# A change to a kernel

A Trainium2 kernel in Tile. Each change is traced through the code before it is run; then its result is given, and at the end why.

## The inputs

From the reference program:

~~~python
D_MODEL = 1024
BATCH = 1
SEQ = 256
DEPTH = 2
POOL_WINDOWS = (2, 4, 8, 16)
N_POOL_GROUPS = len(POOL_WINDOWS)
POOL_WIDTH = D_MODEL // 2
POOL_GROUP = POOL_WIDTH // N_POOL_GROUPS
RET_HEADS = 4
RET_QK_DIM = 64
RET_V_DIM = 128
RET_WIDTH = RET_HEADS * RET_V_DIM
RET_CHUNK = 128
ROPE_BASE = 10000.0
AB_SPLITS = (POOL_WIDTH,
             POOL_WIDTH + RET_HEADS * RET_QK_DIM,
             POOL_WIDTH + 2 * RET_HEADS * RET_QK_DIM,
             POOL_WIDTH + 2 * RET_HEADS * RET_QK_DIM + RET_WIDTH)
AB_IN = POOL_WIDTH + 2 * RET_HEADS * RET_QK_DIM + 2 * RET_WIDTH
AB_OUT_IN = POOL_WIDTH + RET_WIDTH
HGRN_HEADS = 8
HGRN_EXPAND = 128
HGRN_FDIM = HGRN_HEADS * HGRN_EXPAND
HGRN_V_DIM = D_MODEL // HGRN_HEADS
HGRN_CHUNK = 32
C_SPLITS = (HGRN_FDIM, 2 * HGRN_FDIM, 2 * HGRN_FDIM + D_MODEL)
C_IN = 2 * HGRN_FDIM + 2 * D_MODEL
PEER_HEADS = 8
PEER_NKEYS = 128
PEER_EXPERTS = PEER_NKEYS * PEER_NKEYS
PEER_KEY_DIM = 256
PEER_HALF = PEER_KEY_DIM // 2
def setup_inputs(seed=0):
    out = dict(first_inputs(seed))
    for name, value in second_inputs(seed + 1).items():
        if name != "x":
            out[name + "_2"] = value
    return out
def setup_inputs(seed=0):
    import zlib
    import numpy as np
    out = dict(_drawn_inputs(seed))
    spreads = {}
    factors = {'pool_scale': 3.306, 'ret_norm_g': 3.698, 'hgrn_norm_g': 4.118}
    for name, (base, spread) in spreads.items():
        noise = np.random.default_rng([zlib.crc32(name.encode()), seed]).standard_normal(out[name].shape)
        drawn = base * np.exp(spread * noise) if base else spread * noise
        out[name] = jnp.asarray(drawn.astype(out[name].dtype))
    for name, factor in factors.items():
        out[name] = (out[name] * factor).astype(out[name].dtype)
    return out
~~~

## The kernel

This version passes the check below. Parts that the changes do not touch are left out, as marked.

~~~python
import math
from contextlib import ExitStack
import numpy as np
import concourse.bass as bass
import concourse.tile as tile
from concourse import mybir
from concourse.masks import make_identity
from concourse._compat import with_exitstack
F32 = mybir.dt.float32
F32R = mybir.dt.float32r
F16 = mybir.dt.float16
U32 = mybir.dt.uint32
AF = mybir.ActivationFunctionType
ALU = mybir.AluOpType
AX = mybir.AxisListType.X
P = 128
T = 256
NT = 2
D = 1024
KT = D // P
META = 16
L = META + T
NCHUNK = 64
HEADS = 8
TOPK = 16
ALPHA = 4 ** 0.25
LN_EPS = 1e-5
EPS = 1e-6
LOWEST = -3.0e38
TG = 8
GSCALE = 1024.0
URGENT = 400
POOL_EVERY = 3
TAIL = 3
BG_TOP = 1250
BG_GATE = 1250
class Kern:
    def __init__(self, ctx, tc, a):
        self.tc, self.nc, self.a = tc, tc.nc, a
        pool = lambda name, bufs, **kw: ctx.enter_context(tc.tile_pool(name=name, bufs=bufs, **kw))
        self.const = pool("const", 1)
        self.slots = pool("slots", 4)
        self.ring = pool("ring", 2)
        self.xt = pool("xt", 1)
        self.res = pool("res", 1)
        self.ohp = pool("ohp", 2)
        self.small = pool("small", 2)
        self.dram = pool("dram", 2, space=bass.MemoryType.DRAM)
        self.pacc = pool("pacc", 2, space=bass.MemoryType.PSUM)
        self.pmm = pool("pmm", 4, space=bass.MemoryType.PSUM)
        self.queue = []
        nc = self.nc
        self.ident = self.const.tile([P, P], F32, name="ident")
        make_identity(nc, self.ident)
        self.eps_ln = self.const.tile([P, 1], F32, name="eps_ln")
        nc.vector.memset(self.eps_ln, LN_EPS)
        self.eps_rms = self.const.tile([P, 1], F32, name="eps_rms")
        nc.vector.memset(self.eps_rms, EPS)
    def tables(self):
        nc = self.nc
        self.iota_exp = self.const.tile([P, P, TG], F16, name="iota_exp")
        self.iota16 = self.const.tile([P, TOPK], F32, name="iota16")
        nc.gpsimd.dma_start(out=self.iota16, in_=self.a["c_iota"][0:TOPK].partition_broadcast(P))
        ior = self.small.tile([P, P], F32, name="ior", bufs=1)
        nc.gpsimd.dma_start(out=ior, in_=self.a["c_iota"].partition_broadcast(P))
        nc.gpsimd.tensor_copy(self.iota_exp, ior.unsqueeze(2).to_broadcast([P, P, TG]))
    def mm(self):
        return self.pmm.tile([P, 512], F32, tag="mm", name="mm")
    def acc(self):
        return self.pacc.tile([P, 1024], F32, tag="acc", name="acc")
    def slot(self):
        return Carve(self.slots.tile([P, 8192], F32, tag="slot", name="slot"))
    def xsplit_tiles(self):
        xh = self.xt.tile([P, KT, L], F32R, tag="xh", name="xh")
        xl = self.xt.tile([P, KT, L], F32R, tag="xl", name="xl")
        return xh, xl
    def tick(self):
        for g in list(self.queue):
            if next(g, self) is self:
                self.queue.remove(g)
    def drain(self):
        while self.queue:
            self.tick()
    def paced(self, work, budget):
        credit = 0.0
        while True:
            credit += budget
            with self.tc.issue_after(self.last.ins):
                while credit > 0:
                    c = next(work, self)
                    if c is self:
                        return
                    if not c:
                        credit = 0.0
                        break
                    credit -= c
            yield
    def split(self, hi, lo, src, scale=None):
        nc = self.nc
        if scale is None:
            nc.scalar.copy(hi, src)
            return nc.vector.tensor_sub(lo, src, hi)
        else:
            nc.scalar.activation(hi, src, AF.Copy, scale=scale)
            return nc.vector.scalar_tensor_tensor(lo, src, scale, hi.bitcast(F32), op0=ALU.mult, op1=ALU.subtract)
    def feed(self, plan):
        self.pool_every = 0
        def pieces():
            n = 0
            for dram in plan:
                for c in range(dram.shape[0]):
                    r = self.ring.tile([P, 1024], F32, tag="raw", name="raw", bufs=4)
                    hi = self.ring.tile([P, 1024], F32R, tag="hi", name="hi", bufs=3)
                    lo = self.ring.tile([P, 1024], F32R, tag="lo", name="lo", bufs=3)
                    self.nc.sync.dma_start(out=r, in_=dram[c])
                    n += 1
                    if self.pool_every and n % self.pool_every == 0:
                        self.nc.scalar.copy(hi, r)
                        self.nc.gpsimd.tensor_sub(lo, r, hi)
                    else:
                        self.last = self.split(hi, lo, r)
                    yield hi, lo
        self.pieces = pieces()
        self.ahead = []
        self.look(2)
    def look(self, n, after=None):
        with ExitStack() as st:
            if after is not None:
                st.enter_context(self.tc.issue_after(after.ins))
            while len(self.ahead) < n:
                self.ahead.append(next(self.pieces, None))
    def wsplit(self, k=None):
        self.ahead.append(next(self.pieces, None))
        t = self.ahead.pop(0)
        return t if k is None else tuple(x.rearrange("p (k n) -> p k n", k=k) for x in t)
    def to_dmajor(self, xh, xl, src, off, rows, scale_cols=None):
        nc = self.nc
        n = src.shape[-1] // P
        per = min(512 // rows, n)
        last = None
        for k0 in range(0, n, per):
            ps = self.mm()
            m = min(per, n - k0)
            for i in range(m):
                k = k0 + i
                nc.tensor.transpose(ps[:, i * rows:(i + 1) * rows], src[:, k * P:(k + 1) * P],
                                    self.ident[:rows, :rows])
            if scale_cols is None:
                v = ps[:, :m * rows].rearrange("p (k t) -> p k t", k=m)
                last = self.split(xh[:, k0:k0 + m, off:off + rows], xl[:, k0:k0 + m, off:off + rows], v)
            else:
                for i in range(m):
                    k = k0 + i
                    last = self.split(xh[:, k, off:off + rows], xl[:, k, off:off + rows],
                                      ps[:, i * rows:(i + 1) * rows], scale=scale_cols[:, k:k + 1])
        return last
    def mm3(self, out, lhs, rhs, first, last):
        (ah, al), (bh, bl) = lhs, rhs
        nc = self.nc
        nc.tensor.matmul(out, ah, bh, start=first, stop=False)
        nc.tensor.matmul(out, ah, bl, start=False, stop=False)
        nc.tensor.matmul(out, al, bh, start=False, stop=last)
    def bcast_row(self, out, dram_row):
        self.nc.gpsimd.dma_start(out=out, in_=dram_row.partition_broadcast(P))
    def rstd(self, out, var, eps, scale=1.0):
        nc = self.nc
        nc.scalar.activation(out, var, AF.Sqrt, bias=eps[:out.shape[0]], scale=scale)
        nc.vector.reciprocal(out, out)
    def preload_sqrt(self):
        t = self.small.tile([P, 1], F32, name="warm")
        self.tc.keep_in_program_order(self.nc.scalar.activation(t, self.eps_ln, AF.Sqrt))
    def moments(self, src, rows=P):
        nc = self.nc
        st = self.small.tile([P, 2, 6], F32, name="st")
        for i in range(2):
            nc.vector.bn_stats(out=st[:rows, i], in_=src[:, i * 512:(i + 1) * 512])
        mv = self.small.tile([P, 2], F32, name="mv")
        nc.vector.bn_aggr(out=mv[:rows], in_=st[:rows].rearrange("p a b -> p (a b)"))
        return mv
    def layer_norm(self, h, pre, gb, x=None, then=None):
        nc = self.nc
        last = None
        with self.tc.high_priority(URGENT):
            for tb in range(NT):
                src = h[:, tb]
                st = self.small.tile([P, 2, 6], F32, name="st")
                for i in range(2):
                    e = slice(i * 512, (i + 1) * 512)
                    nc.vector.scalar_tensor_tensor(src[:, e], src[:, e], ALPHA, pre[tb][:, e],
                                                   op0=ALU.mult, op1=ALU.add)
                    nc.vector.bn_stats(out=st[:, i], in_=src[:, e])
                mv = self.small.tile([P, 2], F32, name="mv")
                nc.vector.bn_aggr(out=mv, in_=st.rearrange("p a b -> p (a b)"))
                rs = self.small.tile([P, 1], F32, name="rs")
                self.rstd(rs, mv[:, 1:2], self.eps_ln)
                for i in range(2):
                    e = slice(i * 512, (i + 1) * 512)
                    nc.vector.scalar_tensor_tensor(h[:, tb, e], src[:, e], mv[:, 0:1], gb[:, 0, e],
                                                   op0=ALU.subtract, op1=ALU.mult)
                    nc.vector.scalar_tensor_tensor(h[:, tb, e], h[:, tb, e], rs, gb[:, 1, e],
                                                   op0=ALU.mult, op1=ALU.add)
                    if x:
                        last = self.to_dmajor(x[0][:, 4 * i:], x[1][:, 4 * i:], h[:, tb, e], META + tb * P, P)
                if then:
                    last = then(tb)
        if last:
            self.look(2, last)
    def rms_norm(self, h, row, n, x, tb):
        nc = self.nc
        ss = self.small.tile([P, 2], F32, name="ss2")
        for i in range(2):
            e = slice(i * 512, (i + 1) * 512)
            nc.scalar.activation(n[:, tb, e], h[:, tb, e], AF.Square, accum_out=ss[:, i:i + 1])
        rs = self.small.tile([P, 1], F32, name="rs")
        nc.vector.tensor_add(rs, ss[:, 0:1], ss[:, 1:2])
        self.rstd(rs, rs, self.eps_rms, scale=1.0 / D)
        for i in range(2):
            e = slice(i * 512, (i + 1) * 512)
            nc.vector.scalar_tensor_tensor(n[:, tb, e], h[:, tb, e], rs, row[:, e], op0=ALU.mult, op1=ALU.mult)
            if x:
                last = self.to_dmajor(x[0][:, 4 * i:], x[1][:, 4 * i:], n[:, tb, e], META + tb * P, P)
        return last if x else None
    def rms_scale(self, src, rows=P):
        nc = self.nc
        mv = self.moments(src, rows)
        rs = self.small.tile([P, 1], F32, name="rs")
        nc.vector.scalar_tensor_tensor(rs[:rows], mv[:rows, 0:1], mv[:rows, 0:1], mv[:rows, 1:2],
                                       op0=ALU.mult, op1=ALU.add)
        self.rstd(rs[:rows], rs[:rows], self.eps_rms)
        return rs
    def load_rows(self, w, *rows):
        t = w.take([len(rows), D])
        for i, r in enumerate(rows):
            self.bcast_row(t[:, i], r)
        return t
    def spill(self, h):
        d = self.dram.tile([P, NT, D], F32, tag="h", name="hd")
        self.nc.gpsimd.dma_start(out=d, in_=h)
        return d
    def reload(self, w, d):
        h = w.take([NT, D])
        self.nc.gpsimd.dma_start(out=h, in_=d)
        return h
    def opening(self, groups):
        n = [len(g[1]) for g in groups]
        at = [0] * len(groups)
        for part in range(3):
            for i, (out, terms) in enumerate(groups):
                for a, b, p in terms:
                    if p == part:
                        self.nc.tensor.matmul(out, a, b, start=at[i] == 0, stop=at[i] == n[i] - 1)
                        at[i] += 1
    def first_tok(self, xh, xl):
# ... lines 254 to 256 left out
        for tb in range(NT):
            t = slice(META + tb * P, META + (tb + 1) * P)
            terms = []
            for k in range(KT):
                hi, lo = (w[:, k % 4] for w in ws[k // 4])
                terms += [(xh[:, k, t], hi, 0), (xl[:, k, t], hi, 1), (xh[:, k, t], lo, 2)]
            groups.append((ps[tb], terms))
        self.opening(groups)
        self.tick()
        self.tick()
        return ps
    def first_dm(self, xh, xl, off):
        groups = []
        for _ in range(2):
            hi, lo = self.wsplit(KT)
            terms = []
            for k in range(KT):
                terms += [(hi[:, k], xh[:, k, off:], 0), (hi[:, k], xl[:, k, off:], 1), (lo[:, k], xh[:, k, off:], 2)]
            groups.append((self.mm()[:, :L - off], terms))
        self.opening(groups)
        self.tick()
        self.tick()
        return [g[0] for g in groups]
    def proj_tok(self, xh, xl):
        ps = [self.mm()[:, :256] for _ in range(NT)]
        for kk in range(0, KT, 4):
            hi, lo = self.wsplit(4)
            for tb in range(NT):
                t = slice(META + tb * P, META + (tb + 1) * P)
                for i in range(4):
                    k = kk + i
                    self.mm3(ps[tb], (xh[:, k, t], xl[:, k, t]), (hi[:, i], lo[:, i]), k == 0, k == KT - 1)
            self.tick()
        return ps
    def proj_dm(self, xh, xl, off):
        hi, lo = self.wsplit(KT)
        ps = self.mm()[:, :L - off]
        for k in range(KT):
            self.mm3(ps, (hi[:, k], lo[:, k]), (xh[:, k, off:], xl[:, k, off:]), k == 0, k == KT - 1)
        self.tick()
        return ps
    def out_rows(self, n, y, accs, after=lambda k: None):
        def row(yk, w, tb, m, k):
            t, e = slice(tb * P, (tb + 1) * P), slice(m * 512, (m + 1) * 512)
            self.mm3(accs[tb][:, e], (yk[0][:, t], yk[1][:, t]), (w[0][:, e], w[1][:, e]), k == 0, k == n - 1)
        nxt = y(0)
        for k in range(n - TAIL):
            cur, nxt = nxt, y(k + 1)
            w = self.wsplit()
            for tb in range(NT):
                for m in range(2):
                    row(cur, w, tb, m, k)
            self.tick()
            after(k)
        ys = [nxt] + [y(k) for k in range(n - TAIL + 1, n)]
        self.look(TAIL)
        ws = [self.ahead.pop(0) for _ in range(TAIL)]
        for tb in range(NT):
            for m in range(2):
                for i in range(TAIL):
                    row(ys[i], ws[i], tb, m, n - TAIL + i)
    def peer(self, xh, xl, keys, late):
        nc = self.nc
        sc = self.slot()
        ks = self.slot()
        keysT = ks.take([HEADS, 2, P])
        nc.sync.dma_start(out=keysT, in_=keys)
        qsb = [ks.take([2, T]) for _ in range(2)]
        dec = ks.take([NT, 3, P])
        ku = ks.take([NT, 2, P]).bitcast(U32)
        it = ks.take([NT, HEADS * TOPK]).bitcast(F16).rearrange("p b (h i k) -> p b h i k", h=HEADS, i=2)
        eq = ks.take([NT, P * TOPK // 2]).bitcast(F16).rearrange("p b (s k) -> p b s k", k=TOPK)
        S = sc.take([HEADS, NT, 2, P])
        V = sc.take([NT, HEADS, 2, TOPK])
        I = sc.take([NT, HEADS, 2, TOPK]).bitcast(U32)
        best = sc.take([NT, HEADS, TOPK])
        pos = sc.take([NT, HEADS, TOPK]).bitcast(U32)
        work = sc.take([NT, 2, P])
        cand = sc.take([NT, TOPK, TOPK])
        trs = self.res.tile([P, 4, T], F16, tag="trs", name="trs")
        def top16(vals, idx, src, wk):
            n = 340 if src.shape[-1] > P else 210
            nc.vector.max(out=vals[:, 0:8], in_=src)
            yield n
            nc.vector.max_index(out=idx[:, 0:8], in_max=vals[:, 0:8], in_values=src)
            yield n
            nc.vector.match_replace(out=wk, in_to_replace=vals[:, 0:8], in_values=src, imm_value=LOWEST)
            yield n
            nc.vector.max(out=vals[:, 8:16], in_=wk)
            yield n
            nc.vector.max_index(out=idx[:, 8:16], in_max=vals[:, 8:16], in_values=wk)
            yield n
        def abreast(gens):
            while gens:
                for g in list(gens):
                    c = next(g, self)
                    if c is self:
                        gens.remove(g)
                    else:
                        yield c
        def retrieve(h):
            yield from abreast([top16(V[:, tb, h, p], I[:, tb, h, p], S[:, h, tb, p], work[:, tb, p])
                                for tb in range(NT) for p in range(2)])
            for tb in range(NT):
                nc.vector.tensor_add(cand[:, tb], V[:, tb, h, 0].unsqueeze(2).to_broadcast([P, TOPK, TOPK]),
                                     V[:, tb, h, 1].unsqueeze(1).to_broadcast([P, TOPK, TOPK]))
                yield 340
            yield from abreast([top16(best[:, tb, h], pos[:, tb, h], cand[:, tb].rearrange("p a b -> p (a b)"),
                                      work[:, tb].rearrange("p a b -> p (a b)")) for tb in range(NT)])
        def finish(tb):
            f, kt, eqt, itt = dec[:, tb], ku[:, tb], eq[:, tb], it[:, tb]
            g = f[:, 2].rearrange("p (h k) -> p h k", h=HEADS)
            sm = self.small.tile([P, HEADS, 1], F32, tag="sm", name="sm")
            nc.vector.tensor_sub(g, best[:, tb], best[:, tb, :, 0:1].to_broadcast([P, HEADS, TOPK]))
            nc.scalar.activation(g, g, AF.Exp)
            pf = pos[:, tb].rearrange("p h k -> p (h k)")
# ... lines 373 to 378 left out
            for p in range(2):
                e4 = eqt.rearrange("p (h s) k -> p h s k", h=HEADS)
                for i in range(2):
                    s = slice(i * 64, (i + 1) * 64)
                    nc.vector.tensor_tensor(eqt[:, s], f[:, p, s].unsqueeze(2).to_broadcast([P, 64, TOPK]),
                                            self.iota16.unsqueeze(1).to_broadcast([P, 64, TOPK]), op=ALU.is_equal)
                    yield 1150
                    hs = slice(i * 4, (i + 1) * 4)
                    nc.vector.tensor_tensor(e4[:, hs], e4[:, hs],
                                            itt[:, hs, p].unsqueeze(2).to_broadcast([P, 4, TOPK, TOPK]), op=ALU.mult)
                    yield 600
                    nc.vector.tensor_reduce(out=f[:, p, s].unsqueeze(2), in_=eqt[:, s], axis=AX, op=ALU.add)
                    yield 1150
            nc.vector.tensor_reduce(out=sm, in_=g, axis=AX, op=ALU.add)
            nc.vector.reciprocal(sm, sm)
            nc.vector.tensor_scalar_mul(sm, sm, GSCALE)
            nc.vector.tensor_mul(g, g, sm.to_broadcast([P, HEADS, TOPK]))
            yield 800
            yield 0
# ... lines 398 to 400 left out
            c = slice(tb * P, (tb + 1) * P)
            nc.scalar.copy(trs[:, 0:2, c], ps[:, :256].rearrange("p (i t) -> p i t", i=2))
            gt = ps[:, 256:384]
            nc.vector.tensor_copy(trs[:, 2, c], gt)
            nc.vector.tensor_sub(trs[:, 3, c], gt, trs[:, 2, c])
            yield 500
        ready = []
        def retrieval():
            for h in range(HEADS):
                while len(ready) <= h:
                    yield 0
                yield from retrieve(h)
            yield from abreast([finish(0), finish(1)])
        def similar(h, q):
            qs = qsb[h % 2]
            for i in range(2):
                nc.scalar.copy(qs[:, i], q[i])
            yield
            s = self.mm().rearrange("p (t i n) -> p t i n", t=NT, i=2)
            for tb in range(NT):
                for p in range(2):
                    nc.tensor.matmul(s[:, tb, p], qs[:, p, tb * P:(tb + 1) * P], keysT[:, h, p], start=True, stop=True)
            nc.scalar.copy(S[:, h], s)
            ready.append(h)
        def product():
            ps = self.mm().rearrange("p (i t) -> p i t", i=2)
            for i in range(2):
                hi, lo = self.wsplit(KT)
                for k in range(KT):
                    self.mm3(ps[:, i], (hi[:, k], lo[:, k]), (xh[:, k, META:], xl[:, k, META:]), k == 0, k == KT - 1)
                self.tick()
            return ps
        self.queue.append(self.paced(retrieval(), BG_TOP))
        for h in range(HEADS):
            if h == 0:
                q = self.first_dm(xh, xl, META)
            else:
                q = product()
                q = [q[:, 0], q[:, 1]]
            self.queue.append(similar(h, q))
        act = [None] * 4
        half = NCHUNK // 2
        def scores(c):
            q, j = divmod(2 * c, 32)
            if j == 0:
                act[q] = self.slot().take([32, T])
            ps = product()
            nc.scalar.activation(act[q][:, j:j + 2], ps, AF.Gelu)
        def onehots(hf, tg):
            ts = slice(tg * TG, (tg + 1) * TG)
            oh2 = self.ohp.tile([P, P, TG], F16, tag="oh2", name="oh2")
            oh1 = self.ohp.tile([P, 64, TG], F16, tag="oh1", name="oh1", bufs=1)
            nc.vector.tensor_tensor(oh1, self.iota_exp[:, hf * 64:(hf + 1) * 64],
                                    trs[:, 0, ts].unsqueeze(1).to_broadcast([P, 64, TG]), op=ALU.is_equal)
            nc.vector.tensor_tensor(oh2, self.iota_exp, trs[:, 1, ts].unsqueeze(1).to_broadcast([P, P, TG]),
                                    op=ALU.is_equal)
            gs = []
            for i in range(2):
                g = self.ohp.tile([P, 64, TG], F16, tag=f"g{i}", name="g")
                nc.vector.tensor_tensor(g, oh1, trs[:, 2 + i, ts].unsqueeze(1).to_broadcast([P, 64, TG]), op=ALU.mult)
                gs.append(g)
            return ts, oh2, gs
        def apply(hf, ts, oh2, gs):
            G = self.mm().rearrange("p (t j) -> p t j", t=TG)
            for t in range(TG):
                for i in range(2):
                    nc.tensor.matmul(G[:, t], oh2[:, :, t], gs[i][:, :, t], start=i == 0, stop=i == 1)
            for q in range(2):
                v = act[2 * hf + q][:, :, ts].rearrange("p j t -> p t j")
                nc.vector.scalar_tensor_tensor(v, G[:, :, q * 32:(q + 1) * 32], 1.0 / GSCALE, v,
                                               op0=ALU.mult, op1=ALU.mult)
        def gates(hf):
            last = None
            for tg in range(T // TG + 1):
                cur = onehots(hf, tg) if tg < T // TG else None
                yield 1700
                if last:
                    apply(hf, *last)
                    yield 700
                last = cur
        def coef(e):
            q, j = divmod(e, 32)
            ch = self.ring.tile([P, T], F32R, tag="ch", name="ch", bufs=3)
            cl = self.ring.tile([P, T], F32R, tag="cl", name="cl", bufs=3)
            self.split(ch, cl, act[q][:, j])
            return ch, cl
        for c in range(half):
            scores(c)
        self.drain()
        self.queue.append(self.paced(gates(0), BG_GATE))
        for c in range(half, NCHUNK):
            scores(c)
        self.drain()
        self.queue.append(self.paced(gates(1), BG_GATE))
        accs = [self.acc() for _ in range(NT)]
        def after(e):
            if e == NCHUNK - 3:
                self.drain()
            if e == 40:
                self.queue.append(late(accs))
            if e == 2 * NCHUNK - 8:
                self.preload_sqrt()
        self.out_rows(2 * NCHUNK, coef, accs, after)
        return accs
    def mixer_ab(self, xh, xl):
        nc, a = self.nc, self.a
        A, B, Y = self.slot(), self.slot(), self.slot()
# ... lines 508 to 524 left out
        def rotate(dst, ps, tb):
            hv = lambda t: t.rearrange("p (h e i) -> p h e i", h=4, e=2)
            t = tmp[:, tb]
            for e in range(2):
                nc.vector.tensor_mul(hv(t)[:, :, e], hv(ps)[:, :, 1 - e],
                                     rot[:, 1, tb, e * 32:(e + 1) * 32].unsqueeze(1).to_broadcast([P, 4, 32]))
            d = dst.rearrange("p (h i) -> p h i", h=4)
            nc.vector.tensor_mul(d, ps.rearrange("p (h i) -> p h i", h=4),
                                 rot[:, 0, tb].unsqueeze(1).to_broadcast([P, 4, 64]))
            nc.vector.tensor_add(dst, dst, t)
        def retention():
# ... lines 536 to 559 left out
            for tb in range(NT):
                o = oa[:, tb * 512:(tb + 1) * 512]
                for h in range(4):
                    e = slice(h * P, (h + 1) * P)
                    if tb == 0:
                        nc.tensor.matmul(o[:, e], sc[:, h, :P], v[:, 0, e], start=True, stop=True)
                    else:
                        nc.tensor.matmul(o[:, e], sc[:, h, P:T], v[:, 0, e], start=True, stop=False)
                        nc.tensor.matmul(o[:, e], sc[:, h, T:], v[:, 1, e], start=False, stop=True)
                yield
                st = self.small.tile([P, 4, 6], F32, name="hst")
                mv = self.small.tile([P, 4, 2], F32, name="hmv")
                rs = self.small.tile([P, 4, 1], F32, name="hrs")
# ... lines 573 to 577 left out
                for h in range(4):
                    e = slice(h * P, (h + 1) * P)
                    nc.vector.tensor_scalar(yb[:, tb, e], o[:, e], mv[:, h, 0:1], rs[:, h],
                                            op0=ALU.subtract, op1=ALU.mult)
        def pooling():
            while len(done) < 6:
# ... lines 584 to 615 left out
        for tb in range(NT):
            nc.vector.tensor_mul(yb[:, tb], yb[:, tb], sg[:, tb])
        def after(k):
            if k == 0:
                for tb in range(NT):
                    self.to_dmajor(yt[:, 0, 4:], yt[:, 1, 4:], yb[:, tb], tb * P, P, scale_cols=col[:, 4:])
                self.preload_sqrt()
        self.out_rows(KT, lambda k: (yt[:, 0, k], yt[:, 1, k]), accs, after)
        return accs
    def lower_bounds(self, lo_b):
        nc = self.nc
        c = self.small.tile([P, 4, KT], F32, name="lbc", bufs=1)
# ... lines 628 to 644 left out
        d = self.dram.tile([2, D], F32, tag="lb", name="lb")
# ... lines 646 to 648 left out
    def mixer_c(self, xh, xl, lo_b, w):
        nc, a = self.nc, self.a
        A, C, S = self.slot(), self.slot(), self.slot()
# ... lines 652 to 672 left out
        stt = self.small.tile([P, NT, HEADS, 6], F32, name="cst", bufs=1)
        mv = self.small.tile([P, NT, HEADS, 2], F32, name="cmv", bufs=1)
        ss = self.small.tile([P, NT, HEADS, 1], F32, name="css", bufs=1)
# ... lines 676 to 747 left out
        def state_lane(odd):
            for hd in range(odd, HEADS, 2):
                while got["i"] <= hd // 2 or got.get("k", 0) <= 2 * (hd // 4) + 1:
                    yield
                yield from states(hd)
                yield
                got["s", odd] = hd + 1
        def attend_lane(odd):
            for hd in range(odd, HEADS, 2):
                while got["q"] <= hd or got.get(("s", hd % 2), 0) <= hd or got.get("k", 0) <= hd // 2:
                    yield
                yield from attend(hd)
        self.queue += [decays(), state_lane(0), state_lane(1), attend_lane(0), attend_lane(1)]
        for c in range(4):
            ps = self.proj_tok(xh, xl) if c else self.first_tok(xh, xl)
            n = slice(c * 256, (c + 1) * 256)
            for tb in range(NT):
# ... lines 765 to 767 left out
                nc.vector.tensor_add(ft, ft, lo_b[:, 0, n])
                nc.vector.tensor_scalar(ktok[:, tb, n], ft, -1.0, 1.0, op0=ALU.mult, op1=ALU.add)
            got["f"] += 1
        for c in range(4):
# ... lines 772 to 791 left out
        def y(hd):
            e = slice(hd * P, (hd + 1) * P)
            ps = self.mm()[:, :T]
            for tb in range(NT):
                nc.vector.scalar_tensor_tensor(sg[:, tb, e], os[tb][:, e], ss[:, tb, hd], sg[:, tb, e],
                                               op0=ALU.mult, op1=ALU.mult)
                nc.tensor.transpose(ps[:, tb * P:(tb + 1) * P], sg[:, tb, e], self.ident)
            self.split(yh[:, hd, META:], yl[:, hd, META:], ps, scale=col[:, hd:hd + 1])
# ... lines 800 to 804 left out
    def mixer_ssd(self, xh, xl):
        nc, a = self.nc, self.a
        H, G, W = 24, 4, 384
        A, B, C, E = self.slot(), self.slot(), self.slot(), self.slot()
# ... lines 809 to 820 left out
        cw = C.take([20, 5])
        sw = C.take([4, 3])
        col = C.take([12])
        cvr = [E.take([L]) for _ in range(2)]
        xst = [E.take([L]) for _ in range(2)]
        am = E.take([2, 6, P])
        Mt = E.take([2, 6, P])
        cbm = E.take([2, P])
        yo = E.take([2, W])
        row = E.take([3, H])
        dtm = E.take([3, H])
        av = E.take([3, H])
        ea = E.take([NT, H])
        ds = E.take([2, H])
        tot = E.take([H])
        sp = E.take([4, 3 * H])
        ones = E.take([P])
        wdt = E.take([KT, H])
        wdt2 = [self.ring.tile([P, T], F32R, tag=t, name=t, bufs=3)[:, :KT * H].rearrange("p (k n) -> p k n", k=KT)
                for t in ("ch", "cl")]
        scx = E.take([4, L])
        dtd = E.take([L])
        for t, n in ((tri, "c_tri"), (cw, "conv_w"), (sw, "conv_sc"), (col, "ssd_col"), (wdt, "w_dt")):
            nc.scalar.dma_start(out=t, in_=a[n])
        for i, n in enumerate(("dt_bias_2", "a_log_2", "d_skip_2")):
            self.bcast_row(row[:, i], a[n][0])
        nc.gpsimd.memset(ones, 1.0)
        nc.gpsimd.memset(sp, 0.0)
        le, gt = tri[:, 0], tri[:, 1]
        sl = [slice(0, META), slice(META, META + P), slice(META + P, L)]
        rows = [META, P, P]
        got = {"x": 0, "dt": 0, "z": 0, "u0": 0, "u1": 0, "s": 0}
        def steps():
            self.split(*wdt2, wdt)
            yield
            yield
            ps = self.mm()[:H, :L]
            for k in range(KT):
                self.mm3(ps, (wdt2[0][:, k], wdt2[1][:, k]), (xh[:, k], xl[:, k]), k == 0, k == KT - 1)
            nc.scalar.copy(dtd[:H], ps)
            yield
# ... lines 862 to 864 left out
            for b in range(3):
                nc.vector.tensor_add(sp[:rows[b], 0, b * H:(b + 1) * H], ps[:rows[b], b * H:(b + 1) * H], row[:rows[b], 0])
            yield
            x_, e_, z_, w_ = (sp[:, i] for i in range(4))
            nc.vector.tensor_single_scalar(e_, x_, -1.0, op=ALU.mult)
            nc.vector.tensor_tensor(e_, e_, x_, op=ALU.min)
            nc.scalar.activation(e_, e_, AF.Exp)
            nc.scalar.activation(row[:, 1], row[:, 1], AF.Exp)
            yield
            nc.vector.tensor_single_scalar(z_, e_, 2.0, op=ALU.add)
            nc.vector.reciprocal(z_, z_)
            nc.vector.tensor_mul(z_, z_, e_)
            nc.vector.tensor_mul(w_, z_, z_)
            nc.vector.tensor_scalar(e_, w_, 1.0 / 17, 1.0 / 15, op0=ALU.mult, op1=ALU.add)
            yield
            for d in (13, 11, 9, 7, 5, 3, 1):
# ... lines 881 to 886 left out
            dtf = dtm.rearrange("p b h -> p (b h)")
            nc.vector.scalar_tensor_tensor(dtf, e_, 2.0, x_, op0=ALU.mult, op1=ALU.add)
            nc.vector.scalar_tensor_tensor(av, dtm, -1.0, row[:, 1].unsqueeze(1).to_broadcast([P, 3, H]),
                                           op0=ALU.mult, op1=ALU.mult)
            yield
            ps = self.mm()
# ... lines 893 to 902 left out
        def heads(t):
            return t.rearrange("p (h i) -> p h i", i=64)
        def per_head(t, n):
            return t.unsqueeze(2).to_broadcast([t.shape[0], n, 64])
        def turn(m, x):
            yield
# ... lines 909 to 913 left out
            if m < 4:
                e = slice(m * P, (m + 1) * P)
                nc.scalar.copy(Bt[:, 1:, e], ptv)
                nc.scalar.copy(Bt[:META, 0, e], pt[:META, T:T + P])
            else:
                e = slice((m - 8) * P, (m - 7) * P)
                nc.scalar.copy(xs[:, :, e], ptv)
                nc.scalar.copy(xsm[:META, e], pt[:META, T:T + P])
                got["x"] += 1
        def prepare(g):
# ... lines 924 to 927 left out
            for tb in range(NT):
                nc.gpsimd.tensor_mul(heads(y[:, tb, e]), heads(xs[:, tb, e]), per_head(row[:, 2, hs], 6))
            yield
            for tb in range(NT):
# ... lines 932 to 971 left out
        def prepare_lane():
            for g in range(G):
                while got["x"] < 3 * (g + 1) or not got["dt"]:
                    yield
                yield from prepare(g)
        def lane(tb):
            for g in range(G):
                while got["s"] <= g:
                    yield
                yield from unit(g, tb)
                got[f"u{tb}"] = g + 1
        rs = self.small.tile([P, NT, G, 1], F32, name="grs", bufs=1)
        mv = self.small.tile([P, NT, G, 2], F32, name="gmv", bufs=1)
        st = self.small.tile([P, NT, G, 6], F32, name="gst", bufs=1)
# ... lines 986 to 1040 left out
        for tb in range(NT):
# ... lines 1042 to 1044 left out
        def after(k):
            if k == 0:
                for tb in range(NT):
                    self.to_dmajor(yt[:, 0], yt[:, 1], y[:, tb, D:], tb * P, P, scale_cols=col[:, 8:])
                for j in range(4):
                    self.split(yt[:, 0, 4 + j], yt[:, 1, 4 + j], scx[:, j, META:])
                self.preload_sqrt()
        self.out_rows(2 * KT, lambda k: (yh[:, k, META:], yl[:, k, META:]) if k < KT else (yt[:, 0, k - KT], yt[:, 1, k - KT]),
                      accs, after)
        return accs
class Carve:
    def __init__(self, t):
        self.t, self.at = t, 0
    def take(self, shape):
        n = math.prod(shape)
        assert self.at + n <= 8192, (self.at, n)
        v = self.t[:, self.at:self.at + n]
        self.at += n
        if len(shape) == 1:
            return v
        names = "abcd"[:len(shape)]
        pat = f"p ({' '.join(names)}) -> p {' '.join(names)}"
        return v.rearrange(pat, **dict(zip(names, shape)))
def cols_k(w):
    n = w.shape[1] // P
    return np.ascontiguousarray(w.reshape(KT, P, n, P).transpose(2, 1, 0, 3)).reshape(n, P, D)
def halves_k(w):
    n = w.shape[1] // 256
    return np.ascontiguousarray(w.reshape(2, 4, P, n, 256).transpose(3, 0, 2, 1, 4)).reshape(2 * n, P, D)
def rows_k(w):
    return np.ascontiguousarray(w).reshape(-1, P, D)
def keys_t(k):
    return np.ascontiguousarray(k.transpose(3, 0, 1, 2))
def shape_constants():
# ... lines 1079 to 1081 left out
    inv = f32(1.0) / (f32(10000.0) ** np.linspace(0.0, 1.0, 32, dtype=f32))
    ang = t.astype(f32)[:, None] * inv[None, :].astype(f32)
    cos, sin = np.cos(ang).astype(f32), np.sin(ang).astype(f32)
    rot = np.stack([np.concatenate([cos, cos], 1), np.concatenate([-sin, sin], 1)])
    lg = np.log1p(-np.exp2(-5.0 - np.arange(4.0)))
    diff = t[None, :] - i[:, None]
    dec = np.where(diff[:, None] >= 0, 0.125 * np.exp(lg[None, :, None] * np.maximum(diff[:, None], 0)), 0.0)
    band = []
    for w in (2, 4, 8, 16):
        s, u = t[:, None], t[None, :]
        m = np.where((u >= s) & (u - s < w), 1.0 / np.minimum(u + 1, w), 0.0) - (u == s)
        band.append(np.concatenate([m[:P], m[P:, P:]], axis=1))
    same = i[:, None] // 32 == i[None, :] // 32
    le, gt = i[:, None] <= i[None, :], i[:, None] > i[None, :]
    return {
        "c_iota": i.astype(f32),
# ... lines 1098 to 1101 left out
        "c_bgt": (same & gt).astype(f32),
        "c_cm": (i[:, None] // 32 == np.arange(4)[None, :]).astype(f32),
        "c_tri": np.stack([le, gt], axis=1).astype(f32),
    }
def columns(x):
    return np.ascontiguousarray(x.reshape(-1, P).T)
def layouts(i):
# ... lines 1109 to 1116 left out
    order = cat([np.arange(1536, 2560), np.arange(1536)])
    cw = cat([cw, cb[None]])[:, order]
    out = dict(shape_constants())
    out.update(
# ... lines 1121 to 1123 left out
        ab_col=columns(cat([i["pool_scale"][0], i["ret_norm_g"][0]])),
        ab_out=rows_k(i["ab_w_out"][0]),
        c_fi=halves_k(c[:, 1024:3072]),
        c_q=cols_k(c[:, :1024]),
        c_g=halves_k(c[:, 3072:]),
        hgrn_lb=i["hgrn_lb"],
        c_col=columns(i["hgrn_norm_g"][0]),
        c_out=rows_k(i["c_w_out"][0]),
        ln_g=i["ln_g"], ln_b=i["ln_b"],
        meta=i["meta_tokens_2"],
        g_mix_2=i["g_mix_2"], g_ffn_2=i["g_ffn_2"],
        ssd_in=cols_k(cat([xbc[:, order], scc, scx, scb], axis=1)),
        ssd_z=halves_k(z),
        w_dt=np.ascontiguousarray(dt.reshape(KT, P, 24).transpose(1, 0, 2)),
        conv_w=np.ascontiguousarray(cw.reshape(5, 20, P).transpose(2, 1, 0)),
        conv_sc=np.ascontiguousarray(i["conv_sc_w_2"][0].reshape(3, 4, P).transpose(2, 1, 0)),
        dt_bias_2=i["dt_bias_2"], a_log_2=i["a_log_2"], d_skip_2=i["d_skip_2"],
        ssd_col=columns(i["ssd_norm_w_2"][0]),
        ssd_out=rows_k(i["w_out_2"][0]),
        g_final_2=i["g_final_2"],
    )
    tabs = [(i["peer_w_q"][l], i["peer_sub_keys"][l], i["peer_u"][l], i["peer_v"][l]) for l in range(2)]
    tabs.append((i["w_q_2"][0], i["sub_keys_2"][0], i["expert_u_2"][0], i["expert_v_2"][0]))
    for l, (wq, keys, u, v) in enumerate(tabs):
        out[f"wq{l}"], out[f"keys{l}"] = cols_k(wq), keys_t(keys)
        out[f"ut{l}"], out[f"vt{l}"] = cols_k(u.T), rows_k(v)
    return out
PLAN = ("ab_in ab_out wq0 ut0 vt0 c_fi c_q c_g c_out wq1 ut1 vt1 ssd_in ssd_z ssd_out wq2 ut2 vt2").split()
@with_exitstack
def build(ctx, tc, a, out):
    nc = tc.nc
    K = Kern(ctx, tc, a)
    w = K.slot()
    h = w.take([NT, D])
    for tb in range(NT):
        for i in range(2):
            e = slice(i * 512, (i + 1) * 512)
            nc.sync.dma_start(out=h[:, tb, e], in_=a["x"][tb * P:(tb + 1) * P, e])
    x = K.xsplit_tiles()
    for tb in range(NT):
        K.to_dmajor(*x, h[:, tb], META + tb * P, P)
    K.feed([a[n] for n in PLAN])
    K.tables()
    gb = K.load_rows(w, a["ln_g"][0, 0], a["ln_b"][0, 0])
    pre = K.mixer_ab(*x)
    x = K.xsplit_tiles()
    K.layer_norm(h, pre, gb, x)
    hd = K.spill(h)
    kept = {}
    def before_c(accs):
        w = kept["w"] = K.slot()
        kept["gb"] = K.load_rows(w, a["ln_g"][0, 1], a["ln_b"][0, 1])
        kept["lb"] = w.take([2, D])
        kept["h"] = K.reload(w, hd)
        yield from K.lower_bounds(kept["lb"])
    pre = K.peer(*x, a["keys0"], before_c)
    w, h = kept["w"], kept["h"]
    x = K.xsplit_tiles()
    K.layer_norm(h, pre, kept["gb"], x)
    pre = K.mixer_c(*x, kept["lb"], w)
# ... lines 1184 to 1189 left out
    def before_ssd(accs):
        w = kept["w"] = K.slot()
        kept["gb"] = K.load_rows(w, a["ln_g"][1, 1], a["ln_b"][1, 1])
        row = kept["row"] = K.load_rows(w, a["g_mix_2"][0])
        mt = kept["n"] = w.take([NT, D])
        mt = mt[:, 0]
# ... lines 1196 to 1200 left out
        rs = K.rms_scale(mt[:META], META)
        nc.vector.scalar_tensor_tensor(mt[:META], mt[:META], rs[:META], row[:META, 0], op0=ALU.mult, op1=ALU.mult)
        yield
        ps = K.mm()
# ... lines 1205 to 1207 left out
    pre = K.peer(*x, a["keys1"], before_ssd)
    h = kept["h"]
    x = K.xsplit_tiles()
    K.split(x[0][:, :, :META], x[1][:, :, :META], kept["mT"])
    n = kept["n"]
    K.layer_norm(h, pre, kept["gb"], then=lambda tb: K.rms_norm(h, kept["row"][:, 0], n, x, tb))
    hd = K.spill(h)
    pre = K.mixer_ssd(*x)
    w = K.slot()
    row = K.load_rows(w, a["g_ffn_2"][0])
    h = K.reload(w, hd)
    n = w.take([NT, D])
    x = K.xsplit_tiles()
    with tc.high_priority(URGENT):
        for tb in range(NT):
            for i in range(2):
                e = slice(i * 512, (i + 1) * 512)
                nc.vector.tensor_add(h[:, tb, e], h[:, tb, e], pre[tb][:, e])
            last = K.rms_norm(h, row[:, 0], n, x, tb)
    K.look(2, last)
    hd = K.spill(h)
    def before_end(accs):
        w = kept["w"] = K.slot()
        kept["row"] = K.load_rows(w, a["g_final_2"])
        kept["h"] = K.reload(w, hd)
        yield
    pre = K.peer(*x, a["keys2"], before_end)
    h, row = kept["h"], kept["row"]
    n = kept["w"].take([NT, D])
    for tb in range(NT):
        for i in range(2):
            e = slice(i * 512, (i + 1) * 512)
            nc.vector.tensor_add(h[:, tb, e], h[:, tb, e], pre[tb][:, e])
        K.rms_norm(h, row[:, 0], n, None, tb)
        for i in range(2):
            e = slice(i * 512, (i + 1) * 512)
            nc.sync.dma_start(out=out[tb * P:(tb + 1) * P, e], in_=n[:, tb, e])
def kernel(**inputs):
    import concourse.bacc as bacc
    from concourse.bass_utils import run_bass_kernel_spmd
    nc = bacc.Bacc("TRN2", target_bir_lowering=False, num_devices=1)
    arrays = layouts(inputs)
    a = {k: nc.dram_tensor(k, v.shape, mybir.dt.from_np(v.dtype), kind="ExternalInput").ap()
         for k, v in arrays.items()}
    out = nc.dram_tensor("out", (T, D), F32, kind="ExternalOutput").ap()
    with tile.TileContext(nc) as tc:
        build(tc, a, out)
    r = run_bass_kernel_spmd(nc, [arrays], core_ids=[0])
    return np.asarray(r.results[0]["out"]).reshape(1, T, D)
~~~

## The check

Each version is built for the chip and then run in the instruction-level simulator with its race detector on. The run must end, and the outputs must be finite and agree with the reference within bounds. A version can fail by a data race, a semaphore race, a deadlock, NaN or inf, wrong values, a read of memory that it has not written, or a refusal by the build. The simulator fills memory that was never written with NaN and refuses most reads of bytes that still belong to an earlier tile. Tile gives a tile its slot at its first write; tiles of one tag take their slots in the order in which the code first writes them, while other ready work may be reordered; a deadlock over slots is found when the kernel is built.

## Change 1, to the kernel above

~~~diff
--- before.py
+++ after.py
@@ -31,7 +31,7 @@
 GSCALE = 1024.0
 URGENT = 400
 POOL_EVERY = 3
-TAIL = 3
+TAIL = 4
 BG_TOP = 1250
 BG_GATE = 1250
 class Kern:
@@ -107,11 +107,17 @@
         self.pool_every = 0
         def pieces():
             n = 0
-            for dram in plan:
+            for dram, ends in plan:
                 for c in range(dram.shape[0]):
                     r = self.ring.tile([P, 1024], F32, tag="raw", name="raw", bufs=4)
-                    hi = self.ring.tile([P, 1024], F32R, tag="hi", name="hi", bufs=3)
-                    lo = self.ring.tile([P, 1024], F32R, tag="lo", name="lo", bufs=3)
+                    i = c - (dram.shape[0] - TAIL)
+                    if ends and i >= 0:
+                        if i == 0:
+                            tail = self.slot().take([TAIL, 2, 1024]).bitcast(F32R)
+                        hi, lo = tail[:, i, 0], tail[:, i, 1]
+                    else:
+                        hi = self.ring.tile([P, 1024], F32R, tag="hi", name="hi", bufs=3)
+                        lo = self.ring.tile([P, 1024], F32R, tag="lo", name="lo", bufs=3)
                     self.nc.sync.dma_start(out=r, in_=dram[c])
                     n += 1
                     if self.pool_every and n % self.pool_every == 0:
@@ -130,7 +136,7 @@
             while len(self.ahead) < n:
                 self.ahead.append(next(self.pieces, None))
     def wsplit(self, k=None):
-        self.ahead.append(next(self.pieces, None))
+        self.look(3)
         t = self.ahead.pop(0)
         return t if k is None else tuple(x.rearrange("p (k n) -> p k n", k=k) for x in t)
     def to_dmajor(self, xh, xl, src, off, rows, scale_cols=None):
@@ -203,8 +209,6 @@
                         last = self.to_dmajor(x[0][:, 4 * i:], x[1][:, 4 * i:], h[:, tb, e], META + tb * P, P)
                 if then:
                     last = then(tb)
-        if last:
-            self.look(2, last)
     def rms_norm(self, h, row, n, x, tb):
         nc = self.nc
         ss = self.small.tile([P, 2], F32, name="ss2")
@@ -309,7 +313,7 @@
             self.tick()
             after(k)
         ys = [nxt] + [y(k) for k in range(n - TAIL + 1, n)]
-        self.look(TAIL)
+        self.look(TAIL + 3)
         ws = [self.ahead.pop(0) for _ in range(TAIL)]
         for tb in range(NT):
             for m in range(2):
@@ -317,8 +321,8 @@
                     row(ys[i], ws[i], tb, m, n - TAIL + i)
     def peer(self, xh, xl, keys, late):
         nc = self.nc
+        ks = self.slot()
         sc = self.slot()
-        ks = self.slot()
         keysT = ks.take([HEADS, 2, P])
         nc.sync.dma_start(out=keysT, in_=keys)
         qsb = [ks.take([2, T]) for _ in range(2)]
@@ -1149,6 +1153,7 @@
         out[f"ut{l}"], out[f"vt{l}"] = cols_k(u.T), rows_k(v)
     return out
 PLAN = ("ab_in ab_out wq0 ut0 vt0 c_fi c_q c_g c_out wq1 ut1 vt1 ssd_in ssd_z ssd_out wq2 ut2 vt2").split()
+ENDS = ("ab_out", "vt0", "c_out", "vt1", "ssd_out", "vt2")
 @with_exitstack
 def build(ctx, tc, a, out):
     nc = tc.nc
@@ -1162,7 +1167,7 @@
     x = K.xsplit_tiles()
     for tb in range(NT):
         K.to_dmajor(*x, h[:, tb], META + tb * P, P)
-    K.feed([a[n] for n in PLAN])
+    K.feed([(a[n], n in ENDS) for n in PLAN])
     K.tables()
     gb = K.load_rows(w, a["ln_g"][0, 0], a["ln_b"][0, 0])
     pre = K.mixer_ab(*x)
@@ -1223,8 +1228,7 @@
             for i in range(2):
                 e = slice(i * 512, (i + 1) * 512)
                 nc.vector.tensor_add(h[:, tb, e], h[:, tb, e], pre[tb][:, e])
-            last = K.rms_norm(h, row[:, 0], n, x, tb)
-    K.look(2, last)
+            K.rms_norm(h, row[:, 0], n, x, tb)
     hd = K.spill(h)
     def before_end(accs):
         w = kept["w"] = K.slot()
~~~

### Trace

1. The hunks, in order.
- `TAIL` goes from 3 to 4. It sets the loop bound, `ys`, `ws` and chunk indices in `out_rows`.
- `pieces()` takes pairs `(dram, ends)`. The last four chunks of an output matrix go to a tile of tag `slot` instead of tags `hi`/`lo`.
- `wsplit` calls `self.look(3)` in place of one append.
- `layer_norm` loses `self.look(2, last)`.
- `out_rows` uses `look(TAIL + 3)`.
- `peer` swaps the two `self.slot()` calls.
- `ENDS` is new, and `feed` receives pairs.
- The closing `K.look(2, last)` before peer 2 goes.

2. Shapes of the new tile. `take([TAIL, 2, 1024])` is 4·2·1024 = 8192 words, and the assert permits `at + n <= 8192`. `tail[:, i, 0]` is [P, 1024] in F32R, as a ring tile is. It is written by `nc.scalar.copy(hi, src)` and `nc.vector.tensor_sub(lo, src, hi)`, or on a pooled turn by `gpsimd.tensor_sub`, all in SBUF. The `slots` pool keeps its four buffers, so SBUF does not grow.

3. Is `tail` bound before use, and do chunk counts agree? `ab_out` has 8 chunks, so i = 0 at c = 4. `vt` has 16384/128 = 128, so i = 0 at c = 124. `ssd_out` has 16 by `out_rows(2 * KT, ...)`, so c = 12. Each matrix passes i = 0 first, and `i >= 0` selects exactly the four chunks that `ws` pops. `k` runs 0..n-5, then n-4..n-1, so every accumulation step occurs once, with `start` at 0 and `stop` at n-1.

4. Count of `ahead`. `feed` leaves 2. Each `wsplit` fills to 3 and pops to 2, as the old append did. At the end of a loop 2 are left; `look(7)` makes 7 and four pops leave 3. The next `wsplit` finds 3, adds none and pops one. The order of chunks is kept. After `vt2` the generator gives None three times, and nothing pops them.
   For `first_tok`-like use, two chunks are held and two are ahead: four ring tiles over three buffers. The fourth waits for matmuls that do not need it.

5. Can the tail get a slot in the peer? In order of first write: `ks`, `sc`, `act[0..3]`, then `w` from `late`, then the tail. `late` is queued at e = 40, when coefficients 0..31 from `act[0]` are already coded, so `w` can take that slot. Chunk 124 is pulled at k = 122. `act[1]` is last read for e = 63, and `gates(1)` is drained at e = 61. The tail takes `act[1]`'s slot without depending on later work. Swapping the calls in `peer` changes nothing: a slot is given at first write, and `keysT` was already written ahead of `S`.

6. Can `mixer_ab` supply one? Live there: `w` (h, gb), A, B, Y. At k = 2 chunk 4 is pulled, so five tiles share four slots. The tail matmuls read `yt`, one 4-D view and thus within one slot. `yb` and `col` are last used by `after(0)`, coded before the pull. With `w` and `yt` held, two of the four can be released without the tail. The takes are partly left out; this holds for any placement of them.

7. `mixer_c`: `w`, A, C, S are live, and the pull is again at k = 2 if its left-out call uses eight chunks. Only `yh` and `yl` feed the tail rows, at most two slots. `sg`, `col` and `os` end with `y(7)`, which does not read the tail, so it stays ready. At least one slot returns. The `after` of this call is left out and cannot be judged; in the printed calls `preload_sqrt` sits at k = 0 or 120, before the pull, so its fixed program position does not trap the needed work.

8. `mixer_ssd`: A, B, C, E fill the pool after the spilled `w`. `yh` is read only for k < 8; `yt` serves k = 8..15. The pull comes at k = 10. `y`, `col`, `scx` end in `after(0)`. Slots other than `yt`'s can return.

9. Is any paced work tied behind a tail split? `issue_after(self.last.ins)` orders background vector work after the newest split. If a tail split waited for that work, a cycle would arise. `gates(1)` is drained at e = 61, while tail splits begin at 122. `late` is not paced, and the mixers' printed queues use plain generators. That path closes at `if e == NCHUNK - 3: self.drain()`.

10. `coef` against the longer tail. `ch` and `cl` have `bufs=3`, but `ys` now holds coefficients 124..127, four tiles. The fourth needs the slot of 124, whose last reader is `row(ys[0], ws[0], 1, 1, 124)`. In code that row stands after `row(ys[3], ws[3], 0, 0, 127)`, which needs the fourth tile. Is it a cycle?

11. Follow the dependences. `row` for 124 at (tb, m) = (1, 1) writes `accs[1][:, 512:1024]`, 2 KiB and a bank of its own. Its predecessors there are k ≤ 123. It reads `ys[0]` and `ws[0]`, both available. It has no data edge from the row of 127 at (0, 0), which writes another bank. Only code order within TensorE puts one before the other, and Tile may move ready work ahead of blocked work. So rows of 124 can run for all four banks, its `ch`/`cl` are released, and coefficient 127 is written. Within one bank the order 124, 125, 126, 127 stays. If the build held TensorE to code order here, it would be a deadlock; nothing in the code requires that order.
   In the mixers `ys` are views, not new `ch`/`cl` tiles, so the count does not arise.

12. Raw and ring tiles near the end. Four raw buffers may hold the four tail chunks while the slot is awaited; the next matrix's chunks then wait for those splits. The tail rows do not depend on the next chunks. Chunks 121..123 in `hi`/`lo` are released by ordinary rows.

13. Removed `look` calls. Besides pulling two chunks ahead, they gave only issue order after a vector instruction; data waits come from Tile's tracking of each tile. `last` in `layer_norm` is now unused, and `rms_norm` still returns it harmlessly. Read-after-write on `tail` is tracked as on any tile, so no race opens.

14. Weighing. No wrong index, unwritten read or illegal operand was found. The riskiest place is the fourth `ch`/`cl` tile over three buffers, closed by the separate banks of `row`'s `accs[tb][:, e]`, which leave 124's rows ready. Next is the fifth `slot` tile in `mixer_c`, partly hidden. The forecast is a pass, with a build-time deadlock as the main alternative.

Verdict before the run: it passes the check (chance of passing: 66 in 100).

### Result

The version deadlocked.

~~~text
DeadlockException: Deadlock detected!
Tile ch_10367 (needed by I-10369, InstTensorCopy from kernel.py::101) is waiting for a slot of tag 'ch' (without tag= or offset=, a tile's tag is its name) of pool 'ring' (bufs=3); all of that tag's slots are held by ch_10339, ch_10359, ch_10363.
Tile hi_10519 (needed by I-10522, InstTensorCopy from kernel.py::101) is waiting for a slot of tag 'hi' (without tag= or offset=, a tile's tag is its name) of pool 'ring' (bufs=3); all of that tag's slots are held by hi_10380, hi_10386, hi_10392.
Tile raw_10682 (needed by I-10685, InstDMACopy from kernel.py::121) is waiting for a slot of tag 'raw' (without tag= or offset=, a tile's tag is its name) of pool 'ring' (bufs=4); all of that tag's slots are held by raw_10518, raw_10582, raw_10612, raw_10652.
If the tiles on a line above must be live at the same time, raise bufs= for their tag or give some of them another tag.
  line 1257, in kernel: with tile.TileContext(nc) as tc:
~~~

## Why change 1 failed

Another version passed the same check. Against the failing version:

~~~diff
--- before.py
+++ after.py
@@ -453,16 +453,15 @@
         def onehots(hf, tg):
             ts = slice(tg * TG, (tg + 1) * TG)
             oh2 = self.ohp.tile([P, P, TG], F16, tag="oh2", name="oh2")
-            oh1 = self.ohp.tile([P, 64, TG], F16, tag="oh1", name="oh1", bufs=1)
+            gs = [self.ohp.tile([P, 64, TG], F16, tag=f"g{i}", name="g") for i in range(2)]
+            oh1 = gs[0]
             nc.vector.tensor_tensor(oh1, self.iota_exp[:, hf * 64:(hf + 1) * 64],
                                     trs[:, 0, ts].unsqueeze(1).to_broadcast([P, 64, TG]), op=ALU.is_equal)
             nc.vector.tensor_tensor(oh2, self.iota_exp, trs[:, 1, ts].unsqueeze(1).to_broadcast([P, P, TG]),
                                     op=ALU.is_equal)
-            gs = []
-            for i in range(2):
-                g = self.ohp.tile([P, 64, TG], F16, tag=f"g{i}", name="g")
-                nc.vector.tensor_tensor(g, oh1, trs[:, 2 + i, ts].unsqueeze(1).to_broadcast([P, 64, TG]), op=ALU.mult)
-                gs.append(g)
+            for i in (1, 0):
+                nc.vector.tensor_tensor(gs[i], oh1, trs[:, 2 + i, ts].unsqueeze(1).to_broadcast([P, 64, TG]),
+                                        op=ALU.mult)
             return ts, oh2, gs
         def apply(hf, ts, oh2, gs):
             G = self.mm().rearrange("p (t j) -> p t j", t=TG)
@@ -484,8 +483,8 @@
                 last = cur
         def coef(e):
             q, j = divmod(e, 32)
-            ch = self.ring.tile([P, T], F32R, tag="ch", name="ch", bufs=3)
-            cl = self.ring.tile([P, T], F32R, tag="cl", name="cl", bufs=3)
+            ch = self.ring.tile([P, T], F32R, tag="ch", name="ch", bufs=4)
+            cl = self.ring.tile([P, T], F32R, tag="cl", name="cl", bufs=4)
             self.split(ch, cl, act[q][:, j])
             return ch, cl
         for c in range(half):
@@ -840,7 +839,7 @@
         sp = E.take([4, 3 * H])
         ones = E.take([P])
         wdt = E.take([KT, H])
-        wdt2 = [self.ring.tile([P, T], F32R, tag=t, name=t, bufs=3)[:, :KT * H].rearrange("p (k n) -> p k n", k=KT)
+        wdt2 = [self.ring.tile([P, T], F32R, tag=t, name=t, bufs=4)[:, :KT * H].rearrange("p (k n) -> p k n", k=KT)
                 for t in ("ch", "cl")]
         scx = E.take([4, L])
         dtd = E.take([L])
~~~

The message's first `Tile` line shows the fault. Tag `ch` has `bufs=3`, held by ch_10339, ch_10359 and ch_10363, while ch_10367 waits. Likely these are coefficients 124, 125, 126 and 127 of one peer. `cur, nxt = nxt, y(k + 1)` makes 124 at k = 123, and `ys = [nxt] + [y(k) for k in range(n - TAIL + 1, n)]` makes the other three.

With `TAIL = 4`, four coefficients are made ahead of the tail rows. The rows loop over `tb`, then `m`, then `i`. So `row(ys[3], ...)` for the first bank is coded before the last three of the four rows that read `ys[0]`. Coefficient 127 needs 124's buffer, and 124 is released only after all four of its rows. If the matmuls keep code order, as the result indicates, this closes a cycle. The message names the tags, not the matmuls.

The `hi` and `raw` lines likely follow. After the two remaining tail chunks, `self.look(TAIL + 3)` pulls three chunks of the next matrix, which hold `hi` until later matmuls run.

The deciding rule is arithmetic in the code: with `i` innermost and the matmuls in code order, live coefficients equal `TAIL`, so `bufs` must be at least `TAIL`. The passing kernel had three and three. The repair's `bufs=4` in `coef` cures this, and `wdt2`, which shares both tags, is declared with the same count.

On a chip. The build stops while the instructions are being ordered, so no program exists and nothing reaches a chip.

The trace in hindsight. Step 11 went wrong. Step 10 had the right count, four tiles over `bufs=3`, and the right order of rows. Step 11 then dismissed it: "Only code order within TensorE puts one before the other, and Tile may move ready work ahead of blocked work." It treated permission to reorder as a guarantee that rows of 124 would be pulled ahead of the blocked row of 127. It also said that "nothing in the code requires that order", without showing anything that makes the scheduler depart from it.

The printed code gave the warning: `row(ys[i], ws[i], tb, m, n - TAIL + i)` has `i` innermost, so with the matmuls in code order all four coefficients must exist before the second bank starts, and `bufs=3` in `coef` equalled the old `TAIL = 3`. The Trainium skill's PSUM page says that matmuls start and complete in program order, so the engine itself does not run 124's later rows ahead of a waiting row of 127. Only the scheduler could have moved them, and separate banks do not show that it would.

Step 14 rested its pass on that closure. Step 12 is right that the tail rows do not depend on the next chunks.

To carry over. When a change raises how many tiles a loop keeps live at once, count them against `bufs` of every tag they use. Do not close a shortage by assuming that matmuls written later will be moved ahead to free a buffer.
